# A change to a kernel

A Trainium2 kernel in Tile. Each change is traced through the code before it is run; then its result is given, and at the end why.

## The inputs

From the reference program:

~~~python
D_MODEL = 1024
BATCH = 1
SEQ = 1024
DEPTH = 1
MEM_LEN = 256
HEAD_DIM = 64
Q_BLOCK = 128
EPS = 1e-6
SB_HEADS = 8
SB_WIDTH = SB_HEADS * HEAD_DIM
DIL_CONFIG = ((128, 1), (512, 4), (2048, 16))
N_DIL_GROUPS = 3
DIL_HEADS_PER_GROUP = 4
DIL_HEADS = N_DIL_GROUPS * DIL_HEADS_PER_GROUP
DIL_WIDTH = DIL_HEADS * HEAD_DIM
DIL_OUT_WIDTH = DIL_HEADS_PER_GROUP * HEAD_DIM
DIL_STREAM_KEYS = 128
ALIBI_MAX_BIAS = 8.0
MEM_HEADS = 4
MEM_HEAD_DIM = 128
MEM_WIDTH = MEM_HEADS * MEM_HEAD_DIM
N_BRANCHES = 3
IN_WIDTH = 3 * SB_WIDTH + 3 * DIL_WIDTH + MEM_WIDTH
IN_SPLITS = (SB_WIDTH, 2 * SB_WIDTH, 3 * SB_WIDTH,
             3 * SB_WIDTH + DIL_WIDTH, 3 * SB_WIDTH + 2 * DIL_WIDTH, 3 * SB_WIDTH + 3 * DIL_WIDTH)
PEER_HEADS = 8
PEER_KEYS = 128
PEER_EXPERTS = PEER_KEYS * PEER_KEYS
PEER_TOPK = 16
PEER_QDIM = 256
PEER_HALF = PEER_QDIM // 2
PEER_CHUNK = 128
kernel_name = 'hybrid_sb_dilated_mem_peer_block'
_drawn_inputs = setup_inputs
def setup_inputs(seed: int = 0) -> dict:
    key = jax.random.key(seed)
    ks = jax.random.split(key, 24)
    D = D_MODEL
    def nrm(k, shape, scale):
        return jax.random.normal(k, shape, jnp.float32) * scale
    def gain(k, n):
        return 1.0 + 0.02 * jax.random.normal(k, (DEPTH, n), jnp.float32)
    return {
        'x': nrm(ks[0], (BATCH, SEQ, D), 1.0),
        'mem': nrm(ks[1], (BATCH, MEM_LEN, D), 1.0),
        'g_mix': gain(ks[2], D),
        'g_mem': gain(ks[3], D),
        'w_in': nrm(ks[4], (DEPTH, D, IN_WIDTH), D ** -0.5),
        'w_mem_kv': nrm(ks[5], (DEPTH, D, 2 * MEM_WIDTH), D ** -0.5),
        'g_q_dil': gain(ks[6], HEAD_DIM),
        'g_k_dil': gain(ks[7], HEAD_DIM),
        'g_q_mem': gain(ks[8], MEM_HEAD_DIM),
        'g_k_mem': gain(ks[9], MEM_HEAD_DIM),
        'w_o_sb': nrm(ks[10], (DEPTH, SB_WIDTH, D), SB_WIDTH ** -0.5),
        'w_o_dil': nrm(ks[11], (DEPTH, DIL_OUT_WIDTH, D), DIL_OUT_WIDTH ** -0.5),
        'w_o_mem': nrm(ks[12], (DEPTH, MEM_WIDTH, D), MEM_WIDTH ** -0.5),
        'w_gate': nrm(ks[13], (DEPTH, D, N_BRANCHES * D), D ** -0.5),
        'b_gate': nrm(ks[14], (DEPTH, N_BRANCHES * D), 0.02),
        'w_out': nrm(ks[15], (DEPTH, D, D), D ** -0.5),
        'g_ffn': gain(ks[16], D),
        'w_peer_q': nrm(ks[17], (DEPTH, D, PEER_HEADS * PEER_QDIM), D ** -0.5),
        'peer_subkeys': nrm(ks[18], (DEPTH, PEER_HEADS, 2, PEER_KEYS, PEER_HALF), PEER_HALF ** -0.5),
        'peer_u': nrm(ks[19], (DEPTH, PEER_EXPERTS, D), D ** -0.5),
        'peer_v': nrm(ks[20], (DEPTH, PEER_EXPERTS, D), (PEER_HEADS * PEER_TOPK) ** -0.5),
    }
def setup_inputs(seed=0):
    import zlib
    import numpy as np
    out = dict(_drawn_inputs(seed))
    spreads = {}
    factors = {'g_mix': 5.316,
     'g_mem': 8.0,
     'g_q_dil': 8.0,
     'g_k_dil': 8.0,
     'g_q_mem': 8.0,
     'g_k_mem': 8.0,
     'b_gate': 8.0,
     'g_ffn': 42.388}
    for name, (base, spread) in spreads.items():
        noise = np.random.default_rng([zlib.crc32(name.encode()), seed]).standard_normal(out[name].shape)
        drawn = base * np.exp(spread * noise) if base else spread * noise
        out[name] = __import__('jax').numpy.asarray(drawn.astype(out[name].dtype))
    for name, factor in factors.items():
        out[name] = (out[name] * factor).astype(out[name].dtype)
    return out
~~~

## The kernel

This version passes the check below. Parts that the changes do not touch are left out, as marked.

~~~python
from contextlib import ExitStack
import concourse.bass as bass
import concourse.tile as tile
from concourse import mybir
from concourse._compat import with_exitstack
F32 = mybir.dt.float32
BF = mybir.dt.bfloat16
I32 = mybir.dt.int32
U32 = mybir.dt.uint32
AF = mybir.ActivationFunctionType
OP = mybir.AluOpType
AX = mybir.AxisListType.X
PSUM = bass.MemoryType.PSUM
DRAM = bass.MemoryType.DRAM
D = 1024
T = 1024
NT = T // 128
KD = D // 128
MEM = 256
EPS = 1e-6
HUGE = 1e30
SLOPES = [2.0 ** (-8.0 * (i + 1) / 12.0) for i in range(12)]
DIL = ((1, 1), (4, 4), (16, 7))
NB_SB = 12
F32R = mybir.dt.float32r
MANUAL = dict(engines={mybir.EngineType.Activation})
VERBOSE = True
GROUPS = (2, 2, 2, 2)
DENSE = (3, 4, 5)
ND = len(DENSE)
GATES = 3
RATE = (1900,) * 6 + (3600, 3600)
BETA = 1.0
GMAX = max(GROUPS)
NMAX = GMAX * 128
QB = 8
SETS = {AF.Exp: "natural_log_exp_and_others", AF.Ln: "natural_log_exp_and_others",
        AF.Gelu: "gelu_and_others", AF.Tanh: "gelu_and_others"}
class Pipe:
    def __init__(self):
        self.items = []
    def tick(self):
        for it in list(self.items):
            f = it.pop(0)
            if f is not None:
                f()
            if not it:
                self.items.remove(it)
    def push(self, *parts):
        self.items.append(list(parts))
    def flush(self):
        while self.items:
            self.tick()
@with_exitstack
def block_kernel(ctx: ExitStack, tc: tile.TileContext, io):
    nc = tc.nc
    pool = lambda name, bufs, **kw: ctx.enter_context(tc.tile_pool(name=name, bufs=bufs, **kw))
    gat = pool("gat", 7)
    gw = pool("gw", 2)
    keep = pool("keep", 4)
    tk = pool("tk", 1)
    ps = pool("ps", 4, space=PSUM)
    pg = pool("pg", 1, space=PSUM)
    dram = pool("dram", 1, space=DRAM)
    ctx.enter_context(tc.manual_schedule(**MANUAL))
    onehot = keep.tile([96, 32], BF, bufs=1)
    iota = keep.tile([128, 128], F32, bufs=1)
    front = ctx.enter_context(ExitStack())
    pool = lambda name, bufs: front.enter_context(tc.tile_pool(name=name, bufs=bufs))
    const = pool("const", 1)
    wp = pool("wp", 5)
    big = pool("big", 4)
    act = pool("act", 1)
    kvp = pool("kvp", 1)
    tmp = pool("tmp", 2)
    small = pool("small", 2)
    TD = ND * 128
    cost = [0.0]
    table = [None]
    def bank():
        return ps.tile([128, 512], F32, name="bank")
    def mm(out, lhsT, rhs, **kw):
        n = 1
        for d in rhs.shape[1:]:
            n *= d
        cost[0] += 4 * (n / 2.4 + 2.5) * out.shape[0] / 128
        nc.tensor.matmul(out, lhsT, rhs, **kw)
    def flip(out, in_):
        cost[0] += 120
        nc.tensor.transpose(out, in_, ident)
    def actf(out, in_, f, **kw):
        s = SETS.get(f)
        if s and table[0] != s:
            nc.scalar.preload_act_table_set(s)
            table[0] = s
        nc.scalar.activation(out, in_, f, **kw)
    nc.gpsimd.iota(iota, pattern=[[1, 128]], base=0, channel_multiplier=0,
                   allow_small_or_imprecise_dtypes=True)
    dmat = const.tile([128, 128], F32)
    nc.gpsimd.iota(dmat, pattern=[[1, 4], [4, 32]], base=0, channel_multiplier=0,
                   allow_small_or_imprecise_dtypes=True)
    rows = keep.tile([128, 4], F32, bufs=1)
    rint = keep.tile([128, 2], I32, bufs=1)
    nc.gpsimd.iota(rint[:, 0:1], pattern=[[0, 1]], base=0, channel_multiplier=1)
    nc.vector.tensor_scalar(rint[:, 1:2], rint[:, 0:1], 31, None, op0=OP.bitwise_and)
    nc.vector.tensor_scalar(rint[:, 0:1], rint[:, 0:1], 5, None, op0=OP.logical_shift_right)
    nc.vector.tensor_copy(rows[:, 0:2], rint)
    nc.vector.tensor_scalar(rows[:, 1:2], rows[:, 1:2], 4.0, None, op0=OP.mult)
    nc.vector.tensor_add(rows[:, 2:3], rows[:, 0:1], rows[:, 1:2])
    nc.vector.tensor_scalar(dmat, dmat, rows[:, 2:3], None, op0=OP.subtract)
    ident = keep.tile([128, 128], F32, bufs=1)
    nc.vector.tensor_scalar(ident, dmat, 0.0, None, op0=OP.is_equal)
    diagneg = const.tile([128, 128], F32)
    nc.vector.tensor_scalar(diagneg, dmat, 0.0, -HUGE, op0=OP.is_le, op1=OP.mult)
    ntri = const.tile([128, 128], F32)
    nc.vector.tensor_scalar(ntri, dmat, 0.0, -1.0, op0=OP.is_le, op1=OP.mult)
    nones = const.tile([128, 128], F32)
    nc.vector.memset(nones, -1.0)
    ones = const.tile([128, 128], F32)
    nc.vector.memset(ones, 1.0)
    ones64 = const.tile([128, 128], F32)
    nc.vector.memset(ones64, 0.0)
    nc.vector.memset(ones64[0:64, 0:64], 1.0)
    nc.vector.memset(ones64[64:128, 64:128], 1.0)
    iota16 = iota[:, :16]
    pj = tmp.tile([96, 32], I32, name="onm")
    nc.gpsimd.iota(pj, pattern=[[-1, 32]], base=0, channel_multiplier=1)
    nc.vector.tensor_scalar(pj, pj, 31, None, op0=OP.bitwise_and)
    nc.vector.tensor_scalar(onehot, pj, 0.0, None, op0=OP.is_equal)
    gofs, gwid, gnum, o = [], [], [], 0
    for dil, nb in DIL:
        gofs.append(o)
        gwid.append(128 if dil == 1 else 32)
        gnum.append(nb + 1 if dil == 1 else min(NT, nb + GMAX))
        o += gnum[-1] * gwid[-1]
    EW = max(o, 2 * NMAX, 2 * MEM)
    gaps = const.tile([128, o], F32)
    def gap_tables():
        d32 = tmp.tile([128, 32], F32, name="on")
        nc.vector.tensor_scalar(d32, iota[:, :32], 4.0, rows[:, 1:2], op0=OP.mult, op1=OP.subtract)
        for (dil, nb), o, w, num in zip(DIL, gofs, gwid, gnum):
            diff = dmat if dil == 1 else d32
            for bd in range(num):
                c = o + (num - 1 - bd) * w
                t = gaps[:, c:c + w]
                bad = tmp.tile([128, 128], F32, name="on")[:, :w]
                b2 = tmp.tile([128, 128], F32, name="onm")[:, :w]
# ... lines 148 to 151 left out
                if dil > 4:
                    gi = small.tile([128, 32], I32, name="gi")
# ... lines 154 to 158 left out
    vecs = const.tile([128, io["vecs"].shape[1]], F32)
# ... lines 160 to 164 left out
    hb = const.tile([128, 24], F32)
    nc.vector.tensor_scalar(hb, b_gate, 0.5, None, op0=OP.mult)
    gs = const.tile([128, 2], F32)
    nc.vector.tensor_scalar(gs[:, 0:1], gq_dil, 0.125, None, op0=OP.mult)
    nc.vector.tensor_scalar(gs[:, 1:2], gq_mem, 128.0 ** -0.5, None, op0=OP.mult)
    qpad = const.tile([128, 6, NMAX], F32)
    for i in range(6):
        h0 = 64 if i % 2 == 0 else 0
        nc.vector.memset(qpad[h0:h0 + 64, i, :], 0.0)
    c_sbk = dram.tile([4, 128, T], F32, name="c_sbk")
    c_sbv = dram.tile([4, 128, NT, 128], F32, name="c_sbv")
    c_dk = dram.tile([6, 128, T], F32, name="c_dk")
    c_dv = dram.tile([2, 128, NT, 128], F32, name="c_dv")
    c_dvc = dram.tile([4, T // 4, 4, 128], F32, name="c_dvc")
    c_mem = dram.tile([128, 2048], F32, name="c_mem")
    xres = dram.tile([NT, 128, D], F32, name="xres")
    b3d = dram.tile([NT, 4, 3, 4, 8, D], BF, name="b3d")
    h2d = dram.tile([ND, 128, KD, 128], F32, name="h2d")
    seld = dram.tile([ND, 128, 3, 128], F32, name="seld")
    gd = dram.tile([TD // 32, 128, 128, 32], F32, name="gd")
    def load(out, src):
        n = 4
        for d in out.shape:
            n *= d
        cost[0] -= BETA * n / 345.0
        nc.sync.dma_start(out, src)
    def weights(src):
        w = wp.tile([128, 8, 128], F32, name="w")
        n = src.shape[1]
        load(w[:, :n], src)
        return w
    def rstd_rows(ssq, n, dim):
        ms = tmp.tile([128, NMAX], F32, name="ms", bufs=1)
        nc.vector.tensor_scalar(ms[:, :n], ssq, 1.0 / dim, EPS, op0=OP.mult, op1=OP.add)
        y = tmp.tile([128, NMAX], F32, name="rs")
        actf(y[:, :n], ms[:, :n], AF.Ln)
        actf(y[:, :n], y[:, :n], AF.Exp, scale=-0.5)
        a = tmp.tile([128, NMAX], F32, name="nwa", bufs=1)
        nc.vector.tensor_mul(a[:, :n], y[:, :n], ms[:, :n])
        nc.vector.tensor_mul(a[:, :n], a[:, :n], y[:, :n])
        nc.vector.tensor_scalar(a[:, :n], a[:, :n], -0.5, 1.5, op0=OP.mult, op1=OP.add)
        nc.vector.tensor_mul(y[:, :n], y[:, :n], a[:, :n])
        return y
    def norm_T(xT, n, gain, out):
        p = bank()
        for k in range(KD):
            sq = tmp.tile([128, NMAX], F32, name="sq")
            actf(sq[:, :n], xT[:, k, :n], AF.Square)
            mm(p[:, :n], ones, sq[:, :n], start=k == 0, stop=k == KD - 1)
        yield
        y = rstd_rows(p[:, :n], n, D)
        for k in range(KD):
            nc.vector.scalar_tensor_tensor(out[:, k, :n], xT[:, k, :n], gain[:, k:k + 1], y[:, :n],
                                           op0=OP.mult, op1=OP.mult)
        yield
    def proj_T(w, h, n, off=0):
        p = bank()
        for k in range(KD):
            mm(p[:, :n], w[:, off + k, :], h[:, k, :n], start=k == 0, stop=k == KD - 1)
        return p
    def head_norm(p, n, dim, lhs, done):
        sq = tmp.tile([128, NMAX], F32, name="sq")
        actf(sq[:, :n], p[:, :n], AF.Square)
        def part():
            q = bank()
            mm(q[:, :n], lhs, sq[:, :n], start=True, stop=True)
            done(rstd_rows(q[:, :n], n, dim))
        return part
    def proj_v(w, hT, G, v, j0):
        p = bank()
        for i in range(G):
            for k in range(KD):
                mm(p[:, i * 128:(i + 1) * 128], hT[:, k, i * 128:(i + 1) * 128], w[:, k, :],
                   start=k == 0, stop=k == KD - 1)
        actf(v[:, j0:j0 + G, :], p[:, :G * 128].rearrange("p (g c) -> p g c", g=G), AF.Copy)
    def memory_kv(pipe):
        mT = big.tile([128, 8, MEM], F32, name="big")
        load(mT, io["memT"])
        mh = big.tile([128, 8, MEM], F32, name="big")
        yield from norm_T(mT, MEM, g_mem, mh)
        kv = big.tile([128, 2048], F32, name="big")
# ... lines 246 to 249 left out
            def done(y, p=p, h=h):
                nc.vector.scalar_tensor_tensor(kTm[:, h, :], p[:, :MEM], gk_mem, y[:, :MEM],
                                               op0=OP.mult, op1=OP.mult)
# ... lines 253 to 261 left out
    def stick_breaking(pipe, hT, n0, G, oT):
        N = G * 128
        t0 = n0 * 128
        nl = n0 + G - 1
        for p in range(4):
# ... lines 267 to 269 left out
            kv = big.tile([128, 2048], F32, name="big")
            kT = kv[:, :1024]
            v = kv[:, 1024:].rearrange("p (t c) -> p t c", t=NT)
            if n0:
                load(kT[:, :t0], c_sbk[p, :, :t0])
                load(v[:, :n0], c_sbv[p, :, :n0])
            pq = proj_T(wq, hT, N)
            q0 = 2 * (p % 3)
# ... lines 278 to 282 left out
            pk = proj_T(wk, hT, N)
            actf(kT[:, t0:t0 + N], pk[:, :N], AF.Copy)
            pipe.tick()
            yield
# ... lines 287 to 292 left out
            S = tmp.tile([128, 2, NMAX], F32, name="S", bufs=1)
            box = {}
            for b in range(nl, -1, -1):
                dg = b >= n0
                c0 = (b - n0) * 128 if dg else 0
                off = c0 + 128 if dg else 0
                z = bank().rearrange("p (s n) -> p s n", s=2)
                for s in range(2):
                    mm(z[:, s, c0:N], kT[:, b * 128:(b + 1) * 128], qpad[:, q0 + s, c0:N],
                       start=s == 0, stop=False, skip_group_check=True)
                    if dg:
                        mm(z[:, s, c0:c0 + 128], ident, diagneg, start=False, stop=False,
                           skip_group_check=True)
                e = tmp.tile([128, EW], F32, name="e")[:, :2 * NMAX].rearrange("p (s n) -> p s n", s=2)
                actf(e[:, :, c0:N], z[:, :, c0:N], AF.Abs)
                actf(e[:, :, c0:N], e[:, :, c0:N], AF.Exp, scale=-1.0)
                actf(e[:, :, c0:N], e[:, :, c0:N], AF.Ln, bias=1.0)
                sp = tmp.tile([128, 2, NMAX], F32, name="sp")
                nc.vector.scalar_tensor_tensor(sp[:, :, c0:N], z[:, :, c0:N], 0.0, e[:, :, c0:N],
                                               op0=OP.max, op1=OP.add)
                def part1(b=b, c0=c0, off=off, dg=dg, z=z, e=e, sp=sp, S=S):
                    for s in range(2):
                        mm(z[:, s, c0:N], ntri, sp[:, s, c0:N], start=False, stop=False,
                           skip_group_check=True)
                        if off < N:
                            mm(z[:, s, off:N], nones, S[:, s, off:N], start=False, stop=s == 1,
                               skip_group_check=True)
                    actf(e[:, :, c0:N], z[:, :, c0:N], AF.Exp)
                    if b:
# ... lines 322 to 325 left out
                def part2(b=b, c0=c0, e=e, p=p, v=v, box=box):
                    if b == nl:
                        box["o"] = bank()
                    for s in range(2):
                        mm(box["o"][64 * s:64 * s + 64, c0:N], v[:, b, 64 * s:64 * s + 64],
                           e[:, s, c0:N], start=b == nl, stop=b == 0, skip_group_check=True)
                    if b == 0:
                        nc.vector.tensor_copy(oT[:, p, :N], box["o"][:, :N])
# ... lines 334 to 336 left out
    def dilated(pipe, hT, n0, G, oT):
        N = G * 128
        t0 = n0 * 128
        for pp in range(2):
            ks, vs, b0s = [], [], []
            for g, (dil, nb) in enumerate(DIL):
# ... lines 343 to 347 left out
                cap = min(NT, nb + GMAX)
                pool_, name = (kvp, "k0") if g == 0 else (big, "big")
                kv = pool_.tile([128, cap * 128 if g == 0 else 2048], F32, name=name)
                k = kv[:, :cap * 128]
                w0 = (n0 - b0) * 128
                if n0:
                    load(k[:, :w0], c_dk[pr, :, b0 * 128:t0])
                if g == 0:
                    v = kvp.tile([128, cap, 128], F32, name="v")
                    vn = v[:, n0 - b0:n0 - b0 + G]
                    if n0:
                        load(v[:, :n0 - b0], c_dv[pp, :, b0:n0])
                else:
                    v = kv[:, 1024:].rearrange("p (h c d) -> p h c d", h=2, c=4)
                    vn = tmp.tile([128, 2, NMAX], F32, name="sp").rearrange("p s n -> p (s n)")
                    vn = vn[:, :N].rearrange("p (g c) -> p g c", c=128)
                pq = proj_T(wq, hT, N)
                def done_q(y, pq=pq, g=g):
                    for s in range(2):
                        r = slice(64 * s, 64 * s + 64)
                        nc.vector.scalar_tensor_tensor(qpad[r, 2 * g + s, :N], pq[r, :N], gs[r, 0:1],
                                                       y[r, :N], op0=OP.mult, op1=OP.mult)
# ... lines 370 to 374 left out
                def done_k(y, pk=pk, k=k, w0=w0, pr=pr):
                    nc.vector.scalar_tensor_tensor(k[:, w0:w0 + N], pk[:, :N], gk_dil, y[:, :N],
                                                   op0=OP.mult, op1=OP.mult)
                    if n0 + G < NT:
                        nc.scalar.dma_start(c_dk[pr, :, t0:t0 + N], k[:, w0:w0 + N])
# ... lines 380 to 384 left out
                if g == 0:
                    if n0 + G < NT:
                        nc.scalar.dma_start(c_dv[pp, :, n0:n0 + G], vn)
                else:
                    dst = c_dvc[pr - 2, n0 * 32:(n0 + G) * 32].rearrange("(t a) c d -> c a t d", a=32)
                    for c in range(4):
                        nc.scalar.dma_start(dst[c], vn[32 * c:32 * c + 32])
                pipe.tick()
                yield
                ks.append(k)
                vs.append(v)
                b0s.append(b0)
            for g in (1, 2):
                left = (n0 + G - b0s[g]) * 32
                for ch in range(0, left, 128):
                    m = min(128, left - ch)
                    load(vs[g][:m, ch // 128],
                                      c_dvc[2 * g - 2 + pp, b0s[g] * 32 + ch:b0s[g] * 32 + ch + m])
            for i in range(G):
                n = n0 + i
                on = tmp.tile([128, 128], F32, name="on")
                for s in range(2):
                    j = 2 * pp + s
                    P = tmp.tile([128, EW], F32, name="e")
                    chunks, col = [], 0
                    zs = bank(), bank()
                    zc = 0
                    for g, (dil, nb) in enumerate(DIL):
                        z = zs[g > 0]
                        w = gwid[g]
                        lo = max(0, n - nb) if g == 0 else b0s[g]
                        cnt = n - lo + 1
                        if g == 0:
                            k0 = (lo - b0s[0]) * 128
                            mm(z[:, :cnt * 128], qpad[:, s, i * 128:(i + 1) * 128], ks[0][:, k0:k0 + cnt * 128],
                               start=True, stop=True)
                            zg = z[:, :cnt * 128]
                            for x in range(cnt):
# ... lines 423 to 437 left out
                    mx = small.tile([128, 4], F32, name="mx", bufs=3)
# ... lines 439 to 444 left out
                    def part0(P=P, chunks=chunks, full=full, sts=[]):
                        sts.clear()
                        for c in range(0, len(chunks), 4):
# ... lines 448 to 451 left out
                            st = tmp.tile([128, 512], F32, name="pT")
# ... lines 453 to 460 left out
                    def part1(chunks=chunks, sts=sts, mx=mx, s=s, on=on, vs=vs):
                        oo = bank()
                        last = len(chunks) - 1
                        for x, (g, ch, m, _) in enumerate(chunks):
                            st = sts[x // 4][:, x % 4 * 128:x % 4 * 128 + 128]
                            if g == 0:
                                mm(oo[:, :64], st, vs[0][:, ch, 64 * s:64 * s + 64], start=x == 0,
                                   stop=x == last, skip_group_check=True)
                            else:
                                for c in range(4):
                                    mm(oo[32 * c:32 * c + 32, :64], st[:m, 32 * c:32 * c + 32],
                                       vs[g][:m, ch, c, 64 * s:64 * s + 64], start=False, stop=x == last,
                                       skip_group_check=True)
                        nc.vector.tensor_scalar(on[:, 64 * s:64 * s + 64], oo[:, :64], mx[:, 3:4],
                                                None, op0=OP.mult)
                    def part2(on=on, i=i, pp=pp):
                        pt = bank()
                        flip(pt[:, :128], on)
                        actf(oT[:, 4 + pp, i * 128:(i + 1) * 128], pt[:, :128], AF.Copy)
                    pipe.tick()
                    pipe.push(part0, part1, *([part2] if s else []))
                    yield
    def memory_attn(pipe, hT, n0, G, oT):
        N = G * 128
        kv = big.tile([128, 2048], F32, name="big")
        load(kv, c_mem)
        kTm = kv[:, :1024].rearrange("p (h m) -> p h m", h=4)
        vm = kv[:, 1024:].rearrange("p (m c) -> p m c", m=2)
        for h in range(4):
            pq = proj_T(weights(io["w_in"][NB_SB + 18 + h]), hT, N)
            box = {}
            def done(y, pq=pq, box=box):
                q = box["q"] = tmp.tile([128, NMAX], F32, name="q")
                nc.vector.scalar_tensor_tensor(q[:, :N], pq[:, :N], gs[:, 1:2], y[:, :N],
                                               op0=OP.mult, op1=OP.mult)
            def scores(h=h, box=box):
                z = bank().rearrange("p (g m) -> p g m", g=2)
                for i in range(G):
                    mm(z[:, i, :], box["q"][:, i * 128:(i + 1) * 128], kTm[:, h, :], start=True, stop=True)
                mx = box["mx"] = small.tile([128, 8], F32, name="mxm")
                nc.vector.tensor_reduce(mx[:, 0:G], z[:, :G, :], AX, OP.max)
                nc.vector.tensor_scalar(mx[:, 2:2 + G], mx[:, 0:G], -1.0, None, op0=OP.mult)
                P = box["P"] = tmp.tile([128, EW], F32, name="e")[:, :2 * MEM].rearrange("p (i m) -> p i m", i=2)
                for i in range(G):
                    actf(P[:, i, :], z[:, i, :], AF.Exp, bias=mx[:, 2 + i:3 + i],
                         accum_out=mx[:, 4 + i:5 + i])
                nc.vector.reciprocal(mx[:, 6:6 + G], mx[:, 4:4 + G])
            def mix(h=h, box=box):
                pt = bank()
                for i in range(G):
                    for m in range(2):
                        flip(pt[:, (2 * i + m) * 128:(2 * i + m + 1) * 128],
                             box["P"][:, i, m * 128:(m + 1) * 128])
                st = tmp.tile([128, 512], F32, name="pT")
                actf(st[:, :G * 256], pt[:, :G * 256], AF.Copy)
                o = bank()
                for i in range(G):
                    for m in range(2):
                        mm(o[:, i * 128:(i + 1) * 128], st[:, (2 * i + m) * 128:(2 * i + m + 1) * 128],
                           vm[:, m, h * 128:(h + 1) * 128], start=m == 0, stop=m == 1)
                box["on"] = on = tmp.tile([128, 2, 128], F32, name="onm")
# ... lines 522 to 524 left out
            def back(h=h, box=box):
                pt = bank()
                for i in range(G):
                    flip(pt[:, i * 128:(i + 1) * 128], box["on"][:, i, :])
                actf(oT[:, 6 + h, :N], pt[:, :N], AF.Copy)
            part = head_norm(pq, N, 128, ones, done)
            pipe.tick()
            pipe.push(part, scores, mix, back)
            yield
    BR = ((0, 4), (4, 2), (6, 4))
    def gating(pipe, hT, N, oT, mT):
        for n in range(8):
            for br, (k0, nk) in enumerate(BR):
                p = proj_T(weights(io["w_gate"][br * 8 + n]), hT, N)
                t = tmp.tile([128, EW], F32, name="e")
# ... lines 540 to 542 left out
                wo = weights(io["w_o"][n][:, k0:k0 + nk])
                y = bank()
                for k in range(nk):
                    mm(y[:, :N], wo[:, k, :], oT[:, k0 + k, :N], start=k == 0, stop=k == nk - 1)
                if br == 0:
                    nc.vector.scalar_tensor_tensor(mT[:, n, :N], t[:, :N], 1.0, y[:, :N], op0=OP.add,
                                                   op1=OP.mult)
                else:
                    nc.vector.scalar_tensor_tensor(t[:, :N], t[:, :N], 1.0, y[:, :N], op0=OP.add,
                                                   op1=OP.mult)
                    nc.vector.tensor_add(mT[:, n, :N], mT[:, n, :N], t[:, :N])
                yield 1
    def out_proj(mT, n0, G, x2):
        for i in range(G):
            load(x2[:, i, :], io["x"][n0 + i])
        for c in range(8):
            w = weights(io["w_out"][c])
            p = bank()
            for i in range(G):
                for k in range(8):
                    mm(p[:, i * 128:(i + 1) * 128], mT[:, k, i * 128:(i + 1) * 128], w[:, k, :],
                       start=k == 0, stop=k == 7)
            xs = x2[:, :G, c * 128:(c + 1) * 128]
# ... lines 566 to 569 left out
    def ffn_norm(x2, n0, G, h2T):
        gffn = gw.tile([128, D], F32, name="row")
        load(gffn, bass.AP(tensor=io["g_ffn"].tensor, offset=io["g_ffn"].offset,
                                        ap=[[0, 128], [1, D]]))
        for i in range(G):
            n = n0 + i
            nc.scalar.dma_start(xres[n], x2[:, i, :])
            h2 = big.tile([128, D], F32, name="big")
            st = small.tile([128, 4], F32, name="st")
# ... lines 579 to 589 left out
            for k in range(0, 8, 4):
                pt = bank()
                for j in range(4):
                    flip(pt[:, j * 128:(j + 1) * 128], h2[:, (k + j) * 128:(k + j + 1) * 128])
                actf(h2T[:, k:k + 4, i * 128:(i + 1) * 128], pt.rearrange("p (a b) -> p a b", a=4), AF.Copy)
            if n in DENSE:
                nc.scalar.dma_start(h2d[DENSE.index(n)], h2T[:, :, i * 128:(i + 1) * 128])
            for part in range(3 if n not in DENSE else 0):
                b = gw.tile([128, D], BF, name="part")
# ... lines 599 to 605 left out
    def top16(vals, idx, data):
        nc.vector.max(vals[:, 0:8], data)
        nc.vector.max_index(idx[:, 0:8], vals[:, 0:8], data)
        nc.vector.match_replace(data, vals[:, 0:8], data, -3e38)
        nc.vector.max(vals[:, 8:16], data)
        nc.vector.max_index(idx[:, 8:16], vals[:, 8:16], data)
    def select(pipe, h2T, n0, G, out):
        N = G * 128
        subk = big.tile([128, 16, 128], F32, name="big")
        load(subk, io["subk"])
        scs = [tk.tile([128, 16, 128], F32, name=f"sc{i}") for i in range(G)]
        for hp in range(16):
            p = proj_T(weights(io["w_pq"][hp]), h2T, N)
            q = tmp.tile([128, NMAX], F32, name="q")
            actf(q[:, :N], p[:, :N], AF.Copy)
            def part(hp=hp, q=q):
                z = bank()
                for i in range(G):
                    mm(z[:, i * 128:(i + 1) * 128], q[:, i * 128:(i + 1) * 128], subk[:, hp, :],
                       start=True, stop=True)
                for i in range(G):
                    actf(scs[i][:, hp, :], z[:, i * 128:(i + 1) * 128], AF.Copy)
            pipe.tick()
            pipe.push(part)
            yield
        pipe.flush()
        side.append(topk(n0, G, scs, out))
    def topk(n0, G, scs, out):
        for i in range(G):
            s16 = tk.tile([128, 8, 2, 16], F32, name="s16")
            i16 = tk.tile([128, 8, 2, 16], U32, name="i16")
# ... lines 637 to 640 left out
            f16 = tk.tile([128, 8, 2, 16], F32, name="f16")
            nc.vector.tensor_copy(f16, i16)
            ts = tk.tile([128, 8, 16], F32, name="ts")
            pos = tk.tile([128, 8, 16], U32, name="pos")
            for h in range(8):
                cand = room[:, h % 4 * 256:h % 4 * 256 + 256].rearrange("p (a b) -> p a b", a=16)
                nc.vector.tensor_add(cand, s16[:, h, 0, :, None].to_broadcast([128, 16, 16]),
                                     s16[:, h, 1, None, :].to_broadcast([128, 16, 16]))
                top16(ts[:, h, :], pos[:, h, :], cand.rearrange("p a b -> p (a b)"))
                yield
            sel = room[:, 1024:1280].rearrange("p (a b) -> p a b", a=2)
            for half in range(2):
                ab = tk.tile([128, 8, 16], U32, name="ab")
                if half == 0:
                    nc.vector.tensor_scalar(ab, pos, 4, None, op0=OP.logical_shift_right)
                else:
                    nc.vector.tensor_scalar(ab, pos, 15, None, op0=OP.bitwise_and)
                af = room[:, 1280:1408].rearrange("p (a b) -> p a b", a=8)
                nc.vector.tensor_copy(af, ab)
                for h in range(8):
                    oh = room[:, h % 4 * 256:h % 4 * 256 + 256].rearrange("p (a b) -> p a b", a=16)
                    nc.vector.tensor_tensor(oh, af[:, h, :, None].to_broadcast([128, 16, 16]),
                                            iota16[:, None, :].to_broadcast([128, 16, 16]), OP.is_equal)
                    nc.vector.tensor_mul(oh, oh, f16[:, h, half, None, :].to_broadcast([128, 16, 16]))
                    nc.vector.tensor_reduce(sel[:, half, h * 16:(h + 1) * 16], oh, AX, OP.add)
                    if h % 2:
# ... lines 667 to 669 left out
            ge = room[:, 1536:1664].rearrange("p (a b) -> p a b", a=8)
            nc.vector.tensor_sub(ge, ts, ts[:, :, 0:1].to_broadcast([128, 8, 16]))
            actf(ge, ge, AF.Exp)
            sm = room[:, 1664:1672]
            nc.vector.tensor_reduce(sm, ge, AX, OP.add)
            nc.vector.reciprocal(sm, sm)
            nc.vector.tensor_mul(ge, ge, sm[:, :, None].to_broadcast([128, 8, 16]))
            yield
            pt = bank()
            if n0 + i in DENSE:
                flip(pt[:, 0:128], sel[:, 0, :])
                flip(pt[:, 128:256], sel[:, 1, :])
                flip(pt[:, 256:384], ge.rearrange("p a b -> p (a b)"))
                st = room[:, :384].rearrange("p (a b) -> p a b", a=3)
                actf(st, pt[:, :384].rearrange("p (a b) -> p a b", a=3), AF.Copy)
                nc.scalar.dma_start(seld[DENSE.index(n0 + i)], st)
                stored.append(n0 + i)
                yield
                continue
            flip(pt[:, 0:128], idx)
            flip(pt[:, 128:256], ge.rearrange("p a b -> p (a b)"))
            iT = keep.tile([128, 128], I32, name="iT")
            nc.vector.tensor_copy(iT, pt[:, 0:128])
            gT = keep.tile([128, 128], F32, name="gT")
            nc.vector.tensor_copy(gT, pt[:, 128:256])
            out.append((n0 + i, iT, gT))
            yield
    def phase1(gidx, n0, G, out):
        N = G * 128
        pipe = Pipe()
        xT = big.tile([128, 8, NMAX], F32, name="big")
        load(xT[:, :, :N], io["xT"][:, :, n0 * 128:n0 * 128 + N])
        hT = big.tile([128, 8, NMAX], F32, name="big")
        yield from norm_T(xT, N, g_mix, hT)
        if gidx == 0:
            yield from memory_kv(pipe)
            gap_tables()
        oT = act.tile([128, 10, NMAX], F32, name="oT")
        yield from stick_breaking(pipe, hT, n0, G, oT)
        yield from dilated(pipe, hT, n0, G, oT)
        yield from memory_attn(pipe, hT, n0, G, oT)
        mT = big.tile([128, 8, NMAX], F32, name="big")
        pipe.flush()
        yield from gating(pipe, hT, N, oT, mT)
        x2 = big.tile([128, GMAX, D], F32, name="big")
        yield from out_proj(mT, n0, G, x2)
        h2T = big.tile([128, 8, NMAX], F32, name="big")
        yield from ffn_norm(x2, n0, G, h2T)
        yield from select(pipe, h2T, n0, G, out)
    def experts(n, iT, gT):
        po = pg.tile([128, D], F32, name="po")
        row = gw.tile([128, D], F32, name="row")
        nc.sync.dma_start(row, xres[n])
        late = None
        for j in range(32):
            c, jj = divmod(j, QB)
            if jj == 0:
                b3 = gw.tile([96, D], BF, name="b3")
                nc.sync.dma_start(b3, b3d[n, c].rearrange("s q j d -> (s q j) d"))
            acts = gw.tile([128, 4], F32, name="acts")
            uvs = []
            for q in range(4):
                tok = 32 * q + j
                uv = gat.tile([128, 2 * D], F32, name="uv")
                uvs.append(uv)
                nc.gpsimd.indirect_dma_start(out=uv, out_offset=None, in_=io["uv"],
                                             in_offset=bass.IndirectOffsetOnAxis(ap=iT[:, tok:tok + 1], axis=0))
                pb = pg.tile([128, D], F32, name="pb")
                r = q * 8 + jj
                for hh in range(2):
                    nc.tensor.matmul(pb[:, hh * 512:(hh + 1) * 512], onehot[:, r:r + 1].to_broadcast([96, 128]),
                                     b3[:, hh * 512:(hh + 1) * 512], start=True, stop=True)
                nc.vector.scalar_tensor_tensor(uv[:, :D], uv[:, :D], 1.0, pb, op0=OP.mult, op1=OP.mult,
                                               accum_out=acts[:, q:q + 1])
                if late is not None and q == 0:
                    late()
                    late = None
                if q == 3:
                    ge = gw.tile([128, 4], F32, name="gel")
                    actf(ge, acts, AF.Gelu)
                    wz = gw.tile([128, 4, 32], F32, name="wz")
                    nc.vector.memset(wz, 0.0)
                    nc.vector.tensor_mul(wz[:, :, j], ge, gT.rearrange("p (q j) -> p q j", q=4)[:, :, j])
                    def late(j=j, uvs=uvs, wz=wz):
                        for hh in range(2):
                            for q in range(4):
                                nc.tensor.matmul(po[32 * q:32 * q + 32, hh * 512:(hh + 1) * 512], wz[:, q, :],
                                                 uvs[q][:, D + hh * 512:D + (hh + 1) * 512], start=j == 0,
                                                 stop=j == 31, skip_group_check=True)
                yield
        late()
        nc.vector.tensor_add(row, row, po)
        nc.scalar.dma_start(io["out"][n], row)
    def mmr(out, lhsT, rhs, **kw):
        cost[0] += rhs.shape[-1] / 2.4 + 3
        nc.tensor.matmul(out, lhsT, rhs, **kw)
    def gate_matrix():
        for i in range(ND):
            sl = tmp.tile([128, 3, 128], F32, name="pT")
            load(sl, seld[i])
            for tb in range(4):
                sg = [big.tile([128, 64, 32], F32, name="big") for _ in range(2)]
                for t4 in range(0, 32, 4):
                    p = bank()
                    for x in range(4):
                        t = tb * 32 + t4 + x
                        ab = tmp.tile([128, 2, 128], F32, name="onm")
                        nc.vector.tensor_scalar(ab[:, 0, :], iota, sl[:, 0, t:t + 1], sl[:, 2, t:t + 1],
                                                op0=OP.is_equal, op1=OP.mult)
                        nc.vector.tensor_scalar(ab[:, 1, :], iota, sl[:, 1, t:t + 1], None,
                                                op0=OP.is_equal)
                        mm(p[:, x * 128:(x + 1) * 128], ab[:, 1, :], ab[:, 0, :], start=True, stop=True)
                    pv = p.rearrange("p (t i) -> p t i", t=4)
                    for h in range(2):
                        actf(sg[h][:, :, t4:t4 + 4].rearrange("p i t -> p t i"),
                             pv[:, :, h * 64:(h + 1) * 64], AF.Copy)
                    yield
                for h in range(2):
                    nc.scalar.dma_start(gd[i * 4 + tb, :, h * 64:(h + 1) * 64, :], sg[h])
    C = 2
    def dense():
        st = ctx.enter_context(ExitStack())
        dp = st.enter_context(tc.tile_pool(name="dp", bufs=2))
        hh = dp.tile([128, KD, TD], F32R, name="hh", bufs=1)
        hl = dp.tile([128, KD, TD], F32R, name="hl", bufs=1)
        acc = dp.tile([128, ND, D], F32, name="acc", bufs=1)
        for i in range(ND):
            r = dp.tile([128, KD, 128], F32, name="ur")
            load(r, h2d[i])
            c = slice(i * 128, (i + 1) * 128)
            actf(hh[:, :, c], r, AF.Copy)
            nc.vector.tensor_sub(hl[:, :, c], r, hh[:, :, c])
            load(acc[:, i, :], xres[DENSE[i]])
        yield
        def split(src, name, bufs):
            r = dp.tile([128, D], F32, name=name + "r")
            load(r, src)
            hi = dp.tile([128, D], F32R, name=name + "h", bufs=bufs)
            lo = dp.tile([128, D], F32R, name=name + "l", bufs=bufs)
            actf(hi, r, AF.Copy)
            nc.vector.tensor_sub(lo, r, hi)
            return hi, lo
        us, vs, ws = {}, {}, {}
        gt = {}
        us[0] = split(io["uT"][0], "u", 2)
        for c in range(128 // C):
            for x in range(C):
                e = c * C + x
                if e % 4 == 0:
                    gt = dp.tile([128, TD // 32, 4, 32], F32, name="g")
                    load(gt, gd[:, :, e:e + 4, :].rearrange("b p i t -> p b i t"))
                if e + 1 < 128:
                    us[e + 1] = split(io["uT"][e + 1], "u", 2)
                vs[x] = split(io["v"][e], "v", C)
                uh, ul = us.pop(e)
                a = bank()
                for k in range(KD):
                    kc = slice(k * 128, (k + 1) * 128)
# ... lines 828 to 830 left out
                w = dp.tile([128, TD], F32, name="w")
# ... lines 832 to 834 left out
                wh = dp.tile([128, TD], F32R, name="wh", bufs=C)
                wl = dp.tile([128, TD], F32R, name="wl", bufs=C)
                actf(wh, w, AF.Copy)
                nc.vector.tensor_sub(wl, w, wh)
                ws[x] = wh, wl
                yield
            for i in range(ND):
                for half in range(2):
                    o = bank()
                    f = slice(half * 512, (half + 1) * 512)
                    for x in range(C):
                        wh, wl = (z[:, i * 128:(i + 1) * 128] for z in ws[x])
                        vh, vl = (z[:, f] for z in vs[x])
                        mmr(o, wh, vh, start=x == 0, stop=False)
                        mmr(o, wh, vl, start=False, stop=False)
                        mmr(o, wl, vh, start=False, stop=x == C - 1)
                    nc.vector.tensor_add(acc[:, i, f], acc[:, i, f], o)
                    yield
        for i in range(ND):
            nc.sync.dma_start(io["out"][DENSE[i]], acc[:, i, :])
    ready, side, stored = [], [], []
    def sides(n):
        while n and side:
            if next(side[0], 0) == 0:
                side.pop(0)
            n -= 1
    gates = gate_matrix()
    def rest():
        n0 = 0
        for g in range(len(GROUPS)):
            for stage in phase1(g, n0, GROUPS[g], ready):
                if g == GATES and stage in (1, 2):
                    while len(stored) < ND:
                        sides(1)
                    if stage == 2:
                        while next(gates, 0) != 0:
                            pass
                    else:
                        next(gates, 0)
                        next(gates, 0)
                yield
            n0 += GROUPS[g]
        front.close()
        yield from dense()
    state = {"filler": rest(), "spent": 0.0}
    def fill(nside):
        c = cost[0]
        if next(state["filler"], 0) == 0:
            state["filler"] = None
        state["spent"] += cost[0] - c + 50
        c = cost[0]
        sides(nside)
        cost[0] = c
    due = 0.0
    done = 0
    while done < NT - ND or state["filler"] is not None:
        if ready:
            n, iT, gT = ready.pop(0)
            due = state["spent"]
            for _ in experts(n, iT, gT):
                due += RATE[n]
                while state["filler"] is not None and state["spent"] < due:
                    fill(1)
            done += 1
            if VERBOSE:
                print("tile", n, "filler", state["spent"], "due", due)
        else:
            fill(4)
    if VERBOSE:
        print("filler", state["spent"])
def kernel(**inputs):
# ... lines 906 to 910 left out
    def blocks(w):
        k, n = w.shape
        return w.reshape(k // 128, 128, n // 128, 128).transpose(2, 1, 0, 3)
# ... lines 914 to 938 left out
    io = {k: nc.dram_tensor("in_" + k, v.shape, F32, kind="ExternalInput").ap() for k, v in arrays.items()}
    io["out"] = nc.dram_tensor("out", (NT, 128, D), F32, kind="ExternalOutput").ap()
# ... lines 941 to 945 left out
~~~

## The check

Each version is built for the chip and then run in the instruction-level simulator with its race detector on. The run must end, and the outputs must be finite and agree with the reference within bounds. A version can fail by a data race, a semaphore race, a deadlock, NaN or inf, wrong values, a read of memory that it has not written, or a refusal by the build. The simulator fills memory that was never written with NaN and refuses most reads of bytes that still belong to an earlier tile. Tile gives a tile its slot at its first write; tiles of one tag take their slots in the order in which the code first writes them, while other ready work may be reordered; a deadlock over slots is found when the kernel is built. The race detector takes semaphore waits and drains, with what follows from them, as order. Queue order serves between TensorE's matmuls and transposes, except in the row-tile case below; on another engine it does not order a compute instruction's write after an earlier compute instruction's read, whatever the distance. It also counts as data races, when nothing orders them, two engines on one PSUM bank and 32-partition quadrant, reads included; two matmuls from different row tiles of one tiling mode into one bank and quadrant; and two Pool instructions in which different Q7 cores both read or both write the same 16 partitions, the cores being counted from each operand's start partition. A wait on an engine's compute instruction covers its earlier compute instructions. Most reads of SBUF or PSUM bytes last written under another tensor's name are refused, padding included.

## Change 1, to the kernel above

~~~diff
--- before.py
+++ after.py
@@ -29,8 +29,9 @@
 DENSE = (3, 4, 5)
 ND = len(DENSE)
 GATES = 3
-RATE = (1900,) * 6 + (3600, 3600)
-BETA = 1.0
+PAUSE = 2
+RATE = (3600,) * 8
+BETA = 0.0
 GMAX = max(GROUPS)
 NMAX = GMAX * 128
 QB = 8
@@ -55,7 +56,7 @@
 def block_kernel(ctx: ExitStack, tc: tile.TileContext, io):
     nc = tc.nc
     pool = lambda name, bufs, **kw: ctx.enter_context(tc.tile_pool(name=name, bufs=bufs, **kw))
-    gat = pool("gat", 7)
+    gat = pool("gat", 6)
     gw = pool("gw", 2)
     keep = pool("keep", 4)
     tk = pool("tk", 1)
@@ -69,11 +70,12 @@
     pool = lambda name, bufs: front.enter_context(tc.tile_pool(name=name, bufs=bufs))
     const = pool("const", 1)
     wp = pool("wp", 5)
-    big = pool("big", 4)
+    big = pool("big", 5)
     act = pool("act", 1)
     kvp = pool("kvp", 1)
     tmp = pool("tmp", 2)
     small = pool("small", 2)
+    gm = pool("gm", 4)
     TD = ND * 128
     cost = [0.0]
     table = [None]
@@ -114,8 +116,9 @@
     nc.vector.tensor_scalar(diagneg, dmat, 0.0, -HUGE, op0=OP.is_le, op1=OP.mult)
     ntri = const.tile([128, 128], F32)
     nc.vector.tensor_scalar(ntri, dmat, 0.0, -1.0, op0=OP.is_le, op1=OP.mult)
-    nones = const.tile([128, 128], F32)
-    nc.vector.memset(nones, -1.0)
+    none = const.tile([128, 1], F32)
+    nc.vector.memset(none, -1.0)
+    nones = none.to_broadcast([128, 128])
     ones = const.tile([128, 128], F32)
     nc.vector.memset(ones, 1.0)
     ones64 = const.tile([128, 128], F32)
@@ -764,28 +767,43 @@
         cost[0] += rhs.shape[-1] / 2.4 + 3
         nc.tensor.matmul(out, lhsT, rhs, **kw)
     def gate_matrix():
+        late = None
         for i in range(ND):
-            sl = tmp.tile([128, 3, 128], F32, name="pT")
-            load(sl, seld[i])
+            sl = gm.tile([128, 3, 128], F32, name="sl", bufs=1)
+            nc.sync.dma_start(sl, seld[i])
+            yield i
+            yield i
             for tb in range(4):
                 sg = [big.tile([128, 64, 32], F32, name="big") for _ in range(2)]
-                for t4 in range(0, 32, 4):
-                    p = bank()
-                    for x in range(4):
+                for t4 in range(0, 32, 2):
+                    abs_ = []
+                    for x in range(2):
                         t = tb * 32 + t4 + x
-                        ab = tmp.tile([128, 2, 128], F32, name="onm")
+                        ab = gm.tile([128, 2, 128], F32, name="ab")
                         nc.vector.tensor_scalar(ab[:, 0, :], iota, sl[:, 0, t:t + 1], sl[:, 2, t:t + 1],
                                                 op0=OP.is_equal, op1=OP.mult)
                         nc.vector.tensor_scalar(ab[:, 1, :], iota, sl[:, 1, t:t + 1], None,
                                                 op0=OP.is_equal)
-                        mm(p[:, x * 128:(x + 1) * 128], ab[:, 1, :], ab[:, 0, :], start=True, stop=True)
-                    pv = p.rearrange("p (t i) -> p t i", t=4)
-                    for h in range(2):
-                        actf(sg[h][:, :, t4:t4 + 4].rearrange("p i t -> p t i"),
-                             pv[:, :, h * 64:(h + 1) * 64], AF.Copy)
-                    yield
-                for h in range(2):
-                    nc.scalar.dma_start(gd[i * 4 + tb, :, h * 64:(h + 1) * 64, :], sg[h])
+                        abs_.append(ab)
+                    if late:
+                        late()
+                    def late(abs_=abs_, sg=sg, t4=t4, i=i, tb=tb):
+                        p = bank()[:, :256]
+                        for x, ab in enumerate(abs_):
+                            mm(p[:, x * 128:(x + 1) * 128], ab[:, 1, :], ab[:, 0, :], start=True, stop=True)
+                        pv = p.rearrange("p (t i) -> p t i", t=2)
+                        for h in range(2):
+                            actf(sg[h][:, :, t4:t4 + 2].rearrange("p i t -> p t i"),
+                                 pv[:, :, h * 64:(h + 1) * 64], AF.Copy)
+                        if t4 == 30:
+                            for h in range(2):
+                                nc.scalar.dma_start(gd[i * 4 + tb, :, h * 64:(h + 1) * 64, :], sg[h])
+                    yield i
+                late()
+                late = None
+                for _ in range(PAUSE):
+                    yield i
+        yield ND
     C = 2
     def dense():
         st = ctx.enter_context(ExitStack())
@@ -860,18 +878,16 @@
             n -= 1
     gates = gate_matrix()
     def rest():
-        n0 = 0
+        n0 = built = 0
         for g in range(len(GROUPS)):
             for stage in phase1(g, n0, GROUPS[g], ready):
-                if g == GATES and stage in (1, 2):
-                    while len(stored) < ND:
+                if stage and built < ND:
+                    want = sum(n < n0 for n in DENSE)
+                    while len(stored) < want:
                         sides(1)
-                    if stage == 2:
-                        while next(gates, 0) != 0:
-                            pass
-                    else:
-                        next(gates, 0)
-                        next(gates, 0)
+                    for _ in range(999 if stage == 2 else 3 if g == GATES else 2):
+                        if built < want:
+                            built = next(gates)
                 yield
             n0 += GROUPS[g]
         front.close()
~~~

### Trace

1. The diff, hunk by hunk.
- `RATE` becomes 3600 for all eight tiles, `BETA` becomes 0.0, and `PAUSE = 2` is new. These set the build-time interleaving of filler and experts.
- `gat` goes from 7 to 6 slots of tag `uv` (8 KiB a partition each).
- `big` goes from 4 to 5 slots of 8 KiB. Pool `gm` is new: `sl` (1.5 KiB, one slot) and `ab` (1 KiB, four slots).
- `nones` becomes a step-0 view of `none`, [128, 1].
- `gate_matrix` loads `sl` from `seld[i]`, yields its tile index, delays matmuls and copies in `late`, works on two tokens a bank, pauses after each `tb`, and ends with `yield ND`.
- `rest` steps the gates in every group, bounded by `want` and `built`.

2. `RATE` and `BETA`. They enter only `due`, `cost` and `spent`, which choose when `fill` runs. The outer loop still ends only when `done` reaches 5 and the filler is `None`. With `BETA = 0.0`, no load lowers `cost`, and each `fill` adds at least 50 to `spent`. The inner loop therefore terminates.

3. Are six `uv` slots enough? At j=1, q=0 a fifth `uv` is gathered while the four of j=0 are kept by `late`. That call follows the q=0 multiply, so at most five are pinned when `late()` is written, and q=1 may already take the sixth. For q=2 the slot comes from j=0, whose matmuls were emitted earlier. There is no cycle here.

4. Is the broadcast `nones` legal and written? `nc.vector.memset(none, -1.0)` writes all 128 partitions of the one column before any use. The matmul reads partition step one row and free step 0, [128, 128]. Dim 0 still carries the partitions, which is what the Trainium skill's SBUF page asks, and every stationary element is -1.0 as before. `onehot[:, r:r + 1].to_broadcast([96, 128])` shows the same operand form on the same engine, there in bf16. The values stay equal.

5. Space. `gat` gives back 8 KiB, `big` takes 8 KiB, `gm` takes 5.5 KiB, and `nones` gives back somewhat under half a KiB. Net growth is near 5 KiB while the front pools are open. The total is not formed here; a refusal stays possible but nothing printed shows it. `gm` is opened through `front`, so `front.close()` returns it before `dense`.

6. `late` and its captured values. Each `late` binds `abs_`, `sg`, `t4`, `i` and `tb` as defaults. Trip t4=0 makes two `ab` tiles and has no `late` pending. Trip t4=2 makes two more, then runs the t4=0 matmuls. Trip t4=4 needs the first two slots, whose matmuls are already emitted: four slots suffice. After t4=30 the explicit `late()` copies columns 30 and 31 and issues both stores, then clears `late`. Each `sg` is complete, 32 columns, before its store. The bank holds columns 0 to 255, and each matmul has `start=True, stop=True` on columns that nothing accumulates later.

7. Do the `big` tiles deadlock? In group 2 during gating the pinned ones are `hT`, `mT` and two `sg`, which is four of five. `x2` takes the fifth at the loads in `out_proj`. A further `sg` pair can reuse the earlier pair's slots once their stores have been read out, and those stores were emitted before. `hT` has no use after gating. No circular wait appears.

8. Now the indices of `rest`. `GROUPS = (2, 2, 2, 2)`, so n0 is 0, 2, 4, 6 and `DENSE` is 3, 4, 5. `want = sum(n < n0 for n in DENSE)` gives 0, 0, 1, 3.
- Groups 0 and 1: `built < want` is 0 < 0, so no step is taken.
- Group 2: want is 1. `while len(stored) < want: sides(1)` drains the top-k work until tile 3 has issued `nc.scalar.dma_start(seld[DENSE.index(n0 + i)], st)`, that is `seld[0]`. So the load of `seld[0]` follows its write in program order. That side closes.

9. Does the generator stop before touching `seld[1]` in group 2? One tile costs two yields after the load, then for each of four `tb` 16 yields plus `PAUSE` = 2, so 2 + 4 × 18 = 74 values of 0. Gating yields 1 for 8 × 3 × 2 = 48 stages, two steps each, so up to 96 steps. The first 74 of them return 0, and `built` stays 0 that long.
- Steps 49 to 74 return 0, so `built < want` holds.
- Step 75 resumes after the last pause of i=0, enters i=1, executes `sl = gm.tile(...)` and `nc.sync.dma_start(sl, seld[i])` with i=1, and only then reaches `yield i`, returning 1. Now `built` is 1 and the stepping stops.
The stop test sees the new index only after the load has been emitted.

10. Who has written `seld[1]` by then? Its only printed writer is `topk` for tile 4, the first tile of group 2. That generator is appended by `side.append(topk(n0, G, scs, out))` at the end of `select`, which `phase1` starts after `out_proj` and `ffn_norm`. Step 75 falls inside `gating` of group 2, before `out_proj`. So program order puts the read of `seld[1]` ahead of its first write. Dependency tracking can only make the later store wait for this read; it cannot turn the order round. The `seld` tensor is written elsewhere, at `seld[0]`, so the read builds, and it takes 128 × 384 words that nothing wrote.

11. Is the load repeated later? In group 3 `want` is 3, and `while len(stored) < want` drains tiles 4 and 5, but the generator resumes after `yield i` with the old `sl`. There is no second load for i=1. The unwritten words would then enter `is_equal` and `mult` by `sl[:, 2, t]`, where NaN times 0 is NaN, and go through `gd` into `dense`. For i=2, the load comes with `stored` already at 3, so that one is in order.

12. Weighing. The early `seld[1]` load follows from generator order alone and happens on every schedule. NaN in the gate matrix and outputs is its consequence, met later. Space is only a possibility, and steps 3, 6 and 7 leave no slot cycle. The expected first failure is a read of DRAM bytes never written, at the `sl` load for tile 4 during group 2, with NaN as the alternative way it could be reported.

Verdict before the run: it reads memory that it has not written, or goes out of bounds (chance of passing: 4 in 100).

### Result

The version produced NaN or inf.

~~~text
NonfiniteError: seld_157 has 49152 nan elements, 100%
~~~

## Trying a fix

Steps 9 and 10 found this: `seld_157` is the `seld` buffer, and its 49152 NaN elements are step 10's 128 × 384 words of `seld[1]`, loaded unwritten. The index must reach the test on `want` before the load. No other printed load runs ahead this way.

~~~diff
--- before.py
+++ after.py
@@ -770,4 +770,5 @@
         late = None
         for i in range(ND):
+            yield i
             sl = gm.tile([128, 3, 128], F32, name="sl", bufs=1)
             nc.sync.dma_start(sl, seld[i])
~~~

In group 2 the generator yields 1 before touching `seld[1]`, and `built < want` stops it. Group 3 resumes it only after `stored` holds three tiles, so both later loads follow their writes. Each tile gains one yield, 75 values instead of 74, well inside `range(999)`; no tile or byte is added. What remains is a fault hidden behind the early NaN, in the last gate tiles or in `dense`, which seems unlikely. Chance of passing: 88 in 100.

The patched version passed the check.

The run confirms that the early load of `seld[1]` was the fault and that nothing hidden behind it fails the check; the patched version was not run on a chip. The patch cures the fault: the load moves to group 3, after its write. It gives up only that early load, which could never have been right in group 2, and keeps the rest of the change. The new depths, `PAUSE` and `nones` passed only together, so no hunk is proven alone.

## Why change 1 failed

The rule, from the code: a slice of `seld` must be written, in program order, before it is read. `rest` guarantees that only for the tiles that `want` counts, so here its stop test must see a new index before that index's load is emitted. The original kernel ran `while len(stored) < ND` before any `next(gates, 0)`, which put every load behind all three stores. A chip would likewise take stale DRAM for tile 4, by program order.

The trace in hindsight. Steps 8 to 10 decided it, and their counts hold on recounting: 74 yields for i=0, and 48 × 2 = 96 steps in gating.

Step 12 had the place right but named NaN only as the alternative report. It put the NaN in the gate matrix and outputs, "met later", and the verdict named a read of unwritten memory. The message names the `seld` buffer itself, so the NaN was caught at the load's source.

The failing run reached that load, so the build had accepted the space left open in step 5, and no slot cycle stopped it, as steps 3, 6 and 7 held.

To carry over. When a build-time generator is stepped until it yields a new index, check whether the work for that index, above all its load, is emitted before the yield that the stop test reads; then find which group writes those bytes.
